# A change to a kernel

A Trainium2 kernel in raw Bass. Each change is traced through the code before it is run; then its result is given, and at the end why.

## The inputs

From the reference program:

~~~python
D_MODEL = 1024
BATCH = 1
SEQ = 256
DEPTH = 2
N_EVEN = (DEPTH + 1) // 2
N_ODD = DEPTH // 2
CHUNK = 64
CONV_K = 4
LN_EPS = 1e-5
NORM_EPS = 1e-6
RET_H = 4
RET_DK = D_MODEL // 8
RET_DV = D_MODEL // 4
ROPE_BASE = 10000.0
ML_H = 4
ML_DK = D_MODEL // 8
ML_DV = D_MODEL // 4
GLA_H = 4
GLA_DK = D_MODEL // 8
GLA_DV = D_MODEL // 4
GLA_RANK = 16
GLA_TAU = 16.0
SSD_HEADDIM = 64
SSD_DINNER = D_MODEL
SSD_H = SSD_DINNER // SSD_HEADDIM
SSD_GROUPS = 4
SSD_HPG = SSD_H // SSD_GROUPS
SSD_N = 128
N_EXPERTS = 16
N_EXPERT_GROUPS = 4
EXPERTS_PER_GROUP = N_EXPERTS // N_EXPERT_GROUPS
TOP_K = 2
GROUP_SCORE_TOPK = 2
D_FF = D_MODEL // 2
DEEPNORM_ALPHA = (2.0 * DEPTH) ** 0.25
DEEPNORM_BETA = (8.0 * DEPTH) ** -0.25
RET_SPLITS = (RET_H * RET_DK, RET_H * RET_DK, RET_H * RET_DV, RET_H * RET_DV)
ML_SPLITS = (ML_H * ML_DK, ML_H * ML_DK, ML_H * ML_DV, ML_H * ML_DV, ML_H, ML_H)
P_AB = sum(RET_SPLITS) + sum(ML_SPLITS)
MIX_AB = RET_H * RET_DV + ML_H * ML_DV
~~~

The reference program's inputs, by name, type and shape:

~~~text
x: float32 [1, 256, 1024]
positions: int32 [1, 256]
w_in_ab: float32 [1, 1024, 6152]
ret_norm_g: float32 [1, 1024]
ml_conv_w: float32 [1, 4, 1024]
ml_conv_b: float32 [1, 1024]
ml_b_i: float32 [1, 4]
ml_b_f: float32 [1, 4]
ml_norm_g: float32 [1, 1024]
w_out_ab: float32 [1, 2048, 1024]
w_in_cd: float32 [1, 1024, 6176]
gla_w_alpha: float32 [1, 16, 512]
gla_b_alpha: float32 [1, 512]
gla_norm_g: float32 [1, 1024]
ssd_conv_w: float32 [1, 4, 2048]
ssd_conv_b: float32 [1, 2048]
ssd_dt_bias: float32 [1, 16]
ssd_a_log: float32 [1, 16]
ssd_d: float32 [1, 16]
ssd_norm_g: float32 [1, 1024]
w_out_cd: float32 [1, 2048, 1024]
w_router: float32 [1024, 16]
b_router: float32 [16]
moe_w_gate: float32 [2, 16, 1024, 512]
moe_w_up: float32 [2, 16, 1024, 512]
moe_w_down: float32 [2, 16, 512, 1024]
ln_mix_g: float32 [2, 1024]
ln_mix_b: float32 [2, 1024]
ln_ffn_g: float32 [2, 1024]
ln_ffn_b: float32 [2, 1024]
~~~

## The kernel

This version passes the check below. Parts that the changes do not touch are left out, as marked.

~~~python
from contextlib import ExitStack
import numpy as np
import concourse.bass as bass
from concourse import mybir
F32 = mybir.dt.float32
I32 = mybir.dt.int32
ALU = mybir.AluOpType
ACT = mybir.ActivationFunctionType
AX = mybir.AxisListType
P = 128
SEQ = 256
TB = SEQ // P
D = 1024
KC = D // P
UNIT = 512
HEADS = 4
DK = 128
DV = 256
FF = 512
EXPERTS = 16
GROUPS = 4
PER_GROUP = EXPERTS // GROUPS
SSD_HEADS = 16
SSD_HD = 64
GLA_RANK = 16
MIX = 2048
CAUSAL = SEQ + P
# ... lines 28 to 49 left out
C_ID, C_CAP, C_MASK, C_DIST = 0, 128, 128 + CAUSAL, 128 + 2 * CAUSAL
# ... lines 51 to 54 left out
C_ALL = C_RES + P
# ... lines 56 to 64 left out
    half = np.arange(P) % (DK // 2)
# ... lines 66 to 86 left out
ROWS_CD = dict(norm=0, conv_w=16, conv_b=80, b_alpha=96, n=100)
def build(nc, a, out):
    with ExitStack() as ctx:
        def sb(name, shape, dt=F32):
            return ctx.enter_context(nc.sbuf_tensor(name, shape, dt))
        def sem(name):
            return ctx.enter_context(nc.semaphore(name))
        ctx.enter_context(nc.allow_non_contiguous_dma(reason="a few small parameter loads"))
        bank = [ctx.enter_context(nc.psum_tensor(f"bank{i}", [P, 512], F32)) for i in range(8)]
        ring = sb("ring", [P, RING, KC * UNIT])
        consts = sb("consts", [P, C_ALL])
        h = sb("h", [P, TB, D])
        hT = sb("hT", [P, KC, SEQ])
        feat = sb("feat", [P, 24, SEQ])
        tok = sb("tok", [P, 4, TB, D])
        yT = sb("yT", [P, MIX // P, SEQ])
# ... lines 103 to 105 left out
        cols_cd = sb("cols_cd", [P, ROWS_CD["n"]])
# ... lines 107 to 109 left out
        w_router = sb("w_router", [P, KC, EXPERTS])
        b_router = sb("b_router", [P, EXPERTS])
        ln_cols = sb("ln_cols", [P, 2, 2, KC])
        w_logit = sb("w_logit", [P, KC, SLOTS])
        logit_fix = sb("logit_fix", [P, 2, 2, EXPERTS])
        edge = sb("edge", [P, 2, HEADS])
        hits = sb("hits", [P, TB, 25])
# ... lines 117 to 123 stand in the diff
        gate_col = sb("gate_col", [P, 2, TB, 16])
        stat = sb("stat", [P, 8, 6])
        mv = sb("mv", [P, TB, 2])
        rstd = sb("rstd", [P, TB])
        rec = sb("rec", [P, TB])
        eps = sb("eps", [P, 2])
        route = sb("route", [P, 8, TB, EXPERTS])
# ... lines 131 to 136 left out
        cap = consts[:, C_CAP:C_CAP + CAUSAL]
# ... lines 138 to 141 left out
        all_ones = cmask[:, P:2 * P]
        trig = yT[:, 0:4, :].rearrange("p a t -> p (a t)").rearrange("p (a n) -> p a n", n=512)
        pos_i = yT[:, 4, :].bitcast(I32)
        pos_f = yT[:, 5, :]
        angle = yT[:, 6, :]
        turns = yT[:, 7:9, :]
        rot = yT[:, 10:14, :].rearrange("p a t -> p (a t)").rearrange("p (a n) -> p a n", n=512)
        bcum = yT[:, 8:12, :]
# ... lines 150 to 158 stand in the diff
        sil = flat(feat[:, 8:10, :])
        hid = flat(feat[:, 10:12, :])
        hid_t = flat(feat[:, 12:14, :]).rearrange("p (k n) -> p k n", n=P)
        ye = feat[:, 14:22, :].rearrange("p (t a) n -> p t (a n)", t=TB)
        selw = feat[:, 22, :].rearrange("p (t n) -> p t n", t=TB)
        selw_t = feat[:, 23, :].rearrange("p (t n) -> p t n", t=TB)
        sel = tok[:, 1, 0, :].rearrange("p (t e n) -> p t e n", t=TB, n=SLOTS)
# ... lines 166 to 180 left out
        ready = [sem(f"bank{i}_ready") for i in range(8)]
        stored = [sem(f"bank{i}_stored") for i in range(8)]
# ... lines 183 to 195 left out
        h_ready = sem("h_ready")
# ... lines 197 to 199 left out
        dec_arg = sem("dec_arg")
        dec_done = sem("dec_done")
        dec_used = sem("dec_used")
        prob_ready = sem("prob_ready")
# ... lines 204 to 208 left out
        gate_ok = sem("gate_ok")
        var_ready = sem("var_ready")
        rstd_ready = sem("rstd_ready")
        y_done = sem("y_done")
        kscale = sem("kscale")
        kexp = sem("kexp")
        kused = sem("kused")
# ... lines 216 to 221 stand in the diff
        rank_in = sem("rank_in")
        load_ready = sem("load_ready")
        class More:
            def __init__(self, layer):
# ... lines 226 to 231 left out
                self.slots = sem(f"more{layer}_slots")
                self.done = sem(f"more{layer}_done")
# ... lines 234 to 238 left out
            def claim(self, eng, i, b, k):
                if k:
                    eng.wait_ge(self.stored[b], i * MORE_USES[b] + k)
        uses = [0] * 8
        plan = {}
        def job(name, *banks):
            plan[name] = {b: uses[b] for b in banks}
            for b in banks:
                uses[b] += 1
        flip = [0]
        mores = [More(layer) for layer in range(2)]
        def pair_job(name):
            job(name, *((0, 1), (2, 3))[flip[0] % 2])
            flip[0] += 1
# ... lines 253 to 294 left out
        for hd in range(2):
            job(f"s_ret{hd}", 4 + hd % 2)
        pair_job("ab6")
        for hd in range(2):
            job(f"y_ret{hd}", 6 + hd % 2)
        for hd in range(2, 4):
            job(f"s_ret{hd}", 4 + hd % 2)
        pair_job("ab7")
        for hd in range(2, 4):
# ... lines 304 to 308 left out
        for hd in range(2):
            job(f"s_ml{hd}", 4 + hd % 2)
        pair_job("ab10")
        for hd in range(2):
            job(f"y_ml{hd}", 6 + hd % 2)
        for hd in range(2, 4):
            job(f"s_ml{hd}", 4 + hd % 2)
        pair_job("ab11")
        for hd in range(2, 4):
# ... lines 318 to 330 left out
        for n in range(2, 6):
            pair_job(f"cd{n}")
        for hd in range(2):
            job(f"s_gla{hd}", 4 + hd % 2)
        pair_job("cd6")
# ... lines 336 to 359 stand in the diff
        def wait_ready(eng, name, b):
            eng.wait_ge(ready[b], plan[name][b] + 1)
        def wait_stored(eng, name, b):
            eng.wait_ge(stored[b], plan[name][b] + 1)
        def unit_no(layer, n):
# ... lines 365 to 371 stand in the diff
                name = ("ab", "cd")[layer] + str(u)
                b = max(plan[name])
                return ready[b], plan[name][b] + 1
            if u < LAYER_UNITS - 1:
# ... lines 376 to 389 left out
        par_list = [
# ... lines 391 to 405 left out
            (tail_cd[:, :, GLA_RANK:],
             a["w_in_cd"][0, :, CD_TAIL_DT:CD_TAIL_DT + SSD_HEADS].rearrange("(k p) n -> p k n", p=P)),
            (w_alpha[:, :], a["gla_w_alpha"][0]),
            (w_router[:, :, :], a["w_router"].rearrange("(p k) n -> p k n", p=P)),
            (b_router[:, :], a["b_router"].rearrange("(o n) -> o n", o=1).to_broadcast([P, EXPERTS])),
            (ln_cols[:, :, 0, :], a["ln_mix_g"].rearrange("l (p k) -> p l k", p=P)),
            (ln_cols[:, :, 1, :], a["ln_mix_b"].rearrange("l (p k) -> p l k", p=P)),
            (ml_bias[:, 0:1], a["ml_b_i"].rearrange("o n -> n o")),
# ... lines 414 to 420 stand in the diff
        @block.sync
        def _(sp):
            def load(par, count):
                for dst, src in par:
                    sp.dma_start(dst, src).then_inc(count, 16)
            load(par_list[0:1], par_in)
            for b in range(TB):
                sp.dma_start(h[:, b, :], a["x"][0, b * P:(b + 1) * P, :]).then_inc(x_in, 16)
            load(par_list[1:PAR_FIRST], par_in)
            def stream(n, dst, src):
                if n >= RING:
                    sp.wait_ge(*freed(n - RING))
                half = dst.shape[1] // 2
                sp.dma_start(dst[:, 0:half, :], src[:, 0:half, :]).then_inc(ring_full[n % RING], 16)
                sp.dma_start(dst[:, half:, :], src[:, half:, :]).then_inc(ring_rest[n % RING], 16)
            def slot(n, k):
                return ring[:, n % RING, :].rearrange("p (k n) -> p k n", k=k)
            for layer, (units, w_out) in enumerate(((AB_UNITS, "w_out_ab"), (CD_UNITS, "w_out_cd"))):
# ... lines 439 to 453 left out
                def stream_two(n, k, src, half):
                    rows = slice(half * k // 2, (half + 1) * k // 2)
                    for e in range(2):
                        sp.wait_ge(*freed(n + e - RING, half))
                        sp.dma_start(slot(n + e, k)[:, rows, :], src[e][:, rows, :]) \
                            .then_inc((ring_full, ring_rest)[half][(n + e) % RING], 16)
                def stream_pair(i):
                    for j, (src, _, k) in list(enumerate(pair))[0::2]:
                        if i == PAIRS - 1 and j == 4:
                            for c in range(k):
                                for e in range(2):
                                    n = n0 + 6 * i + j + e
                                    sp.wait_ge(*freed(n - RING))
                                    sp.dma_start(slot(n, k)[:, c, :], src[layer, 2 * i + e, :, c, :]) \
                                        .then_inc(last_in[c], 16)
                        elif i != EARLY_PAIR or j >= EARLY:
                            for half in range(2):
                                stream_two(n0 + 6 * i + j, k, src[layer, 2 * i:2 * i + 2], half)
                def fetch_early(j, half):
                    unit = src_of_early[j]
# ... lines 474 to 494 stand in the diff
                fetch_early(0, 1)
                for i in range(1, PAIRS - 1):
                    stream_pair(i)
                sp.wait_ge(load_ready, layer + 1)
                load = sp.value_load(load_i[0:1, 0:1], min_val=0, max_val=P)
                with sp.If(load > SLOTS):
                    at = n0 + 6 * (PAIRS - 2)
                    for j in range(6):
                        sp.wait_ge(ring_full[(at + j) % RING], landed(at + j))
                        sp.wait_ge(ring_rest[(at + j) % RING], landed(at + j))
                    more = mores[layer]
                    with sp.Fori(0, PASSES - 1) as p:
                        with sp.Fori(0, QUADS) as i:
                            for half in range(2):
                                sp.wait_ge(more.slots, p * PAIRS + i * 2 + (half + 1))
# ... lines 510 to 513 left out
                    sp.wait_ge(more.slots, (PASSES - 1) * PAIRS + 1)
# ... lines 515 to 518 left out
            for b in range(TB):
                for q in range(2):
                    cols = slice(q * 512, (q + 1) * 512)
                    sp.wait_ge(row_ready, 2 * b + q + 1)
                    sp.dma_start(out[0, b * P:(b + 1) * P, cols], h[:, b, cols]).then_inc(out_done, 16)
            sp.wait_ge(out_done, 32 * TB)
        @block.gpsimd
        def _(pool):
            lns = [("ln_mix_g", "ln_mix_b", 0), ("ln_ffn_g", "ln_ffn_b", 0),
                   ("ln_mix_g", "ln_mix_b", 1), ("ln_ffn_g", "ln_ffn_b", 1)]
# ... lines 529 to 536 stand in the diff
        def _(pe):
            def claim(name, b):
                if plan[name][b]:
                    pe.wait_ge(stored[b], plan[name][b])
            def mm(o, l, r, start=True, stop=True):
                return nc.tensor.matmul(o, l, r, start=start, stop=stop)
# ... lines 543 to 555 left out
                for j in range(2):
                    for b in plan[f"{tag}{j}"]:
                        wait_stored(pe, f"{tag}{j}", b)
            def unit_in(n):
# ... lines 560 to 569 stand in the diff
                            if m == 0 and k == KC // 2:
                                rest_in(n)
                            last = mm(bank[b][:, (m % 2) * SEQ:(m % 2 + 1) * SEQ], columns(w, k, m), hT[:, k, :],
                                      k == 0, k == KC - 1)
                    last.then_inc(ready[b], 1)
            def token_unit(name, n, ts=range(TB), ks=range(KC)):
                unit_in(n)
                w = ring[:, n % RING, :].rearrange("p (k n) -> p k n", k=KC)
                for t in ts:
                    b = list(plan[name])[t]
                    for k in ks:
                        if k == 0:
                            claim(name, b)
                        if t == 0 and k == KC // 2:
                            rest_in(n)
                        last = mm(bank[b][:, :], hT[:, k, t * P:(t + 1) * P], w[:, k, :], k == 0, k == KC - 1)
                        if k == KC - 1:
                            last.then_inc(ready[b], 1)
            plain = lambda w, k, m: w[:, k, m * P:(m + 1) * P]
            pairs = lambda w, k, m: w[:, k, (m // 2) * SEQ + m % 2:(m // 2 + 1) * SEQ:2]
            def weights_out(layer, u, t, ks=range(4), halves=range(2), done=False):
# ... lines 591 to 607 left out
            def y_turn(layer, n):
                name = f"yturn{layer}_{n}"
                if layer and n < 2:
                    wait_stored(pe, "y_gla3", first_of("y_gla3"))
                else:
                    pe.wait_ge(y_done, 8 * layer + (4, 4, 2 + 4 * (1 - layer), 4 + 4 * (1 - layer))[n])
                src = tok[:, 1 if n < 2 else 3, :, :]
                for q, b in enumerate(plan[name]):
                    claim(name, b)
                    for k in range(2):
                        c = (4 * n + 2 * q + k) % 8
                        for t in range(TB):
                            last = nc.tensor.transpose(bank[b][:, k * SEQ + t * P:k * SEQ + (t + 1) * P],
                                                       src[:, t, c * P:(c + 1) * P], ident)
                    last.then_inc(ready[b], 1)
            def values(name, b, n_prob, v, start_cols=0, width=DV, n_heads=1, den=None, tell=True, slots=None):
                for t in range(TB):
                    for j in range(t + 1):
                        lhs = slots[:, t * P:(t + 1) * P] if j == 0 else slots[:, SEQ:SEQ + P]
                        last = mm(bank[b][:, t * DV + start_cols:t * DV + start_cols + width], lhs, v(j),
                                  j == 0, j == t)
                return last
# ... lines 630 to 703 left out
            def y_ret(hd):
# ... lines 705 to 711 left out
                values("", b, 0, lambda j: tok[:, 0, j, hd * DV:(hd + 1) * DV],
                       slots=prob[:, hd % 2, :]).then_inc(ready[b], 1)
# ... lines 714 to 721 left out
            def y_ml(hd):
# ... lines 723 to 729 left out
                slots = prob[:, hd % 2, :]
# ... lines 731 to 761 left out
            def turned(layer, parts):
                for n in parts:
                    for b in plan[f"yturn{layer}_{n}"]:
                        wait_stored(pe, f"yturn{layer}_{n}", b)
# ... lines 766 to 854 left out
            def experts(layer):
# ... lines 856 to 913 left out
                for i in range(QUADS):
# ... lines 915 to 923 left out
                    for pair in range(2):
                        at = 2 * i + pair
                        rows = lambda k, e: slots_of(xg[i % 2][:, k, :], pair, e)
# ... lines 927 to 965 left out
            def more_experts(layer, it, i):
# ... lines 967 to 984 left out
                for pair in range(2):
                    rows = lambda k, e: slots_of(xg[0][:, k, :], pair, e)
# ... lines 987 to 1003 left out
                    nc.tensor.matmul(bank[4][:, 0:1], zero_row, consts[0:1, 0:1], start=False, stop=False,
                                     skip_group_check=True).then_inc(w.slots, 1)
# ... lines 1006 to 1011 left out
            def overflow(layer, pending):
# ... lines 1013 to 1016 left out
                with pe.If(load > SLOTS):
                    pending()
                    nc.tensor.matmul(bank[4][:, 0:1], zero_row, consts[0:1, 0:1], start=False, stop=False,
                                     skip_group_check=True).then_inc(more.slots, 1)
# ... lines 1021 to 1059 left out
            pe.wait_ge(gate_ok, 2)
# ... lines 1061 to 1077 left out
            def y_gla(hd):
                b = first_of(f"y_gla{hd}")
                claim(f"y_gla{hd}", b)
                wait_stored(pe, f"s_gla{hd}", first_of(f"s_gla{hd}"))
                if hd == 0:
                    for u in (2, 3):
                        for bb in plan[f"cd{u}"]:
                            wait_stored(pe, f"cd{u}", bb)
                values("", b, 0, lambda j: tok[:, 0, j, hd * DV:(hd + 1) * DV],
                       slots=prob[:, hd % 2, :]).then_inc(ready[b], 1)
# ... lines 1088 to 1092 left out
            token_unit("cd4", unit_no(1, 4), (0,))
            y_gla(1)
            token_unit("cd4", unit_no(1, 4), (1,))
            s_gla(2)
            token_unit("cd5", unit_no(1, 5), (0,))
            s_gla(3)
# ... lines 1099 to 1112 stand in the diff
                for q, b in enumerate(plan[f"xs_turn{n}"]):
                    claim(f"xs_turn{n}", b)
                    t, c0 = n // 2, 4 * (n % 2) + 2 * q
                    for c in range(2):
# ... lines 1117 to 1165 stand in the diff
            turn_z(1, 0)
            weights_out(1, 3, 1, ks=(0, 1), halves=(0,))
            router(1, 0)
            weights_out(1, 3, 1, ks=(2, 3), halves=(0,))
            logits(1, 0)
            weights_out(1, 2, 1, halves=(1,), done=True)
# ... lines 1172 to 1177 left out
        def _(act):
            steps = [0]
            roots = [0]
            def step(ins):
                ins.then_inc(act_step, 1)
                steps[0] += 1
            def settle():
                act.wait_ge(act_step, steps[0])
            def fn(o, i, f, **kw):
                return nc.scalar.activation(o, i, f, **kw)
# ... lines 1188 to 1194 left out
            def token_unit(name, f, ts=range(TB)):
                i, half = tok_sets[name]
                for t in ts:
                    b = list(plan[name])[t]
                    wait_ready(act, name, b)
                    fn(tok[:, i, t, half * 512:(half + 1) * 512], bank[b][:, :], f).then_inc(stored[b], 1)
            def root(e, src, t=None):
                roots[0] += 1
                if not t:
                    act.preload_act_table_set("natural_log_exp_and_others")
                act.wait_ge(var_ready, roots[0])
                r = slice(0, TB) if t is None else slice(t, t + 1)
                step(fn(rstd[:, r], src[:, r], ACT.Ln, bias=eps[:, e:e + 1]))
                settle()
                fn(rstd[:, r], rstd[:, r], ACT.Exp, scale=-0.5).then_inc(rstd_ready, 1)
            def y_turns(layer, cols, parts):
                for n in parts:
                    b = list(plan[f"yturn{layer}_{n}"])[1]
                    wait_ready(act, f"yturn{layer}_{n}", b)
                    for k in range(2):
                        c = 4 * n + 2 + k
                        ins = fn(yT[:, c, :], bank[b][:, k * SEQ:(k + 1) * SEQ], ACT.Copy, scale=cols[:, c:c + 1])
                        step(ins) if k == 0 else ins.then_inc(stored[b], 1)
            def conv_unit(name, first, cols, w0, b0, tile0, n_done):
                for m in range(4):
                    b = list(plan[name])[m // 2]
                    wait_ready(act, name, b)
                    fn(feat[:, first + m, :], bank[b][:, (m % 2) * SEQ:(m % 2 + 1) * SEQ], ACT.Identity,
                       scale=cols[:, w0 + tile0 + m:w0 + tile0 + m + 1],
                       bias=cols[:, b0 + tile0 + m:b0 + tile0 + m + 1]).then_inc(conv_first, 1)
# ... lines 1225 to 1232 left out
            fn(trig[:, 0, 0:SEQ], turns[:, 0, :], ACT.Sin).then_inc(trig_done, 1)
            fn(trig[:, 0, SEQ:512], turns[:, 1, :], ACT.Sin).then_inc(trig_done, 1)
# ... lines 1235 to 1291 left out
            def moe(layer):
# ... lines 1293 to 1334 left out
                for i in range(QUADS):
# ... lines 1336 to 1341 left out
                    for pair in range(2):
                        wait_ready(act, f"gate{layer}_{i}{pair}", 2)
                        fn(sil, bank[2][:, :], ACT.Silu).then_inc(stored[2], 1)
                        wait_ready(act, f"hid{layer}_{i}{pair}", 0)
                        fn(flat(hid_t), bank[0][:, :], ACT.Copy).then_inc(stored[0], 1)
# ... lines 1347 to 1354 left out
            for t in range(TB):
                b = list(plan[f"ffn_turn{t}"])[1]
                wait_ready(act, f"ffn_turn{t}", b)
                for k in range(4):
                    g, c = ROWS_AB["ln_g"] + 4 + k, ROWS_AB["ln_b"] + 4 + k
                    ins = fn(hT[:, 4 + k, t * P:(t + 1) * P], bank[b][:, k * P:(k + 1) * P], ACT.Identity,
                             scale=cols_ab[:, g:g + 1], bias=cols_ab[:, c:c + 1])
# ... lines 1362 to 1368 left out
            fn(ssd_par[:, 1:2], ssd_par[:, 1:2], ACT.Exp).then_inc(gate_b, 1)
# ... lines 1370 to 1372 left out
            fn(flat(gtmp), flat(gtmp), ACT.Ln, bias=1.0).then_inc(gate_b, 1)
            def gla_head(hd):
                act.wait_ge(dec_arg, hd + 1)
                fn(dec[:, hd, 0:SEQ], dec[:, hd, 0:SEQ], ACT.Exp, scale=1.0 / GLA_TAU).then_inc(dec_done, 1)
                fn(dec[:, hd, SEQ:], bcum[:, hd, P:], ACT.Exp, scale=1.0 / GLA_TAU,
                   bias=edge[:, 1, hd:hd + 1]).then_inc(kexp, 1)
                fn(k_far[:, hd % 2, :], bcum[:, hd, 0:P], ACT.Exp, scale=-1.0 / GLA_TAU,
                   bias=edge[:, 0, hd:hd + 1]).then_inc(kexp, 1)
                if hd:
                    wait_ready(act, f"s_gla{hd - 1}", first_of(f"s_gla{hd - 1}"))
                for i in range(SEQ // GLA_BLOCK):
                    s, k = i // 4 * P, 8 * hd + i
                    fn(k_blocks[:, i, :], bcum[:, hd, s:s + P], ACT.Exp, scale=-1.0 / GLA_TAU,
                       bias=gate_col[:, 0, :, :].rearrange("p a b -> p (a b)")[:, k:k + 1]).then_inc(kexp, 1)
# ... lines 1387 to 1393 left out
            token_unit("cd4", ACT.Silu)
            root(1, mv[:, :, 1])
            root(1, mv[:, :, 1])
            gla_head(3)
            token_unit("cd5", ACT.Silu)
            root(1, mv[:, :, 1])
# ... lines 1400 to 1421 stand in the diff
            V = nc.vector
            steps = [0]
            roots = [0]
            lns = [0]
            def step(ins):
                ins.then_inc(dve_step, 1)
                steps[0] += 1
            def settle():
                dve.wait_ge(dve_step, steps[0])
            def link(ins):
                step(ins)
                settle()
# ... lines 1434 to 1474 left out
            def rotate(name, first):
                for q, b in enumerate(plan[name]):
# ... lines 1477 to 1486 left out
                    V.tensor_tensor(feat[:, first + 2 * q:first + 2 * q + 2, :], two(rot[:, 0, :]),
                                    two(rot[:, 1, :]), ALU.add).then_inc(rot_ready, 1)
# ... lines 1489 to 1513 left out
            def logit_weights(layer):
                wide = lambda x: x.rearrange("p (k o) -> p k o", o=1).to_broadcast([P, KC, EXPERTS])
# ... lines 1516 to 1527 left out
            def decay_args(name, heads, buf, n0):
                for q, b in enumerate(plan[name]):
                    wait_ready(dve, name, b)
                    for r in (2 * q, 2 * q + 1):
                        for j in range(2):
                            ins = V.scalar_tensor_tensor(
                                out=buf(r)[:, j * SEQ:j * SEQ + SEQ - j * P],
                                in0=bank[b][:, (r % 2) * SEQ + j * P:(r % 2 + 1) * SEQ],
                                scalar=heads(r, j), in1=cap[:, j * SEQ:j * SEQ + SEQ - j * P],
                                op0=ALU.add, op1=ALU.min)
                            if j == 0:
                                step(ins)
                            else:
                                ins.then_inc(stored[b] if r % 2 else dec_arg, 1)
# ... lines 1542 to 1561 left out
            def wait_root():
                roots[0] += 1
                dve.wait_ge(rstd_ready, roots[0])
                dve.wait_ge(var_ready, roots[0])
            def decayed(s_name, b, n_prob, scale, factor, n_dec):
                wait_ready(dve, s_name, b)
                dve.wait_ge(dec_done, n_dec) if n_dec else None
                return V.scalar_tensor_tensor(out=prob[:, n_prob % 2, :], in0=bank[b][:, 0:CAUSAL], scalar=scale,
                                              in1=factor, op0=ALU.mult, op1=ALU.mult)
# ... lines 1571 to 1596 left out
            def taps(name, first, cols, w0, n_tiles, tile0, n_done):
                for m in range(4):
                    b = list(plan[name])[m // 2]
                    dve.wait_ge(conv_first, n_done + m + 1)
                    for back in (1, 2, 3):
                        o = feat[:, first + m, back:SEQ]
                        c = w0 + (3 - back) * n_tiles + tile0 + m
                        ins = V.scalar_tensor_tensor(
                            out=o, in0=bank[b][:, (m % 2) * SEQ:(m % 2 + 1) * SEQ - back],
                            scalar=cols[:, c:c + 1], in1=o, op0=ALU.mult, op1=ALU.add)
                        link(ins) if back < 3 else ins.then_inc(conv_sum, 1)
# ... lines 1608 to 1613 left out
            def y_turns(layer, cols, parts):
                for n in parts:
                    b = list(plan[f"yturn{layer}_{n}"])[0]
                    wait_ready(dve, f"yturn{layer}_{n}", b)
                    for k in range(2):
                        c = 4 * n + k
                        ins = V.tensor_scalar(yT[:, c, :], bank[b][:, k * SEQ:(k + 1) * SEQ], cols[:, c:c + 1], None,
                                              ALU.mult)
                        step(ins) if k == 0 else ins.then_inc(stored[b], 1)
# ... lines 1623 to 1913 left out
            def gla_head(hd):
                blocks = lambda x: x.rearrange("p (i c) -> p i c", c=GLA_BLOCK)
                V.tensor_tensor(blocks(dec[:, hd, 0:SEQ]), blocks(bcum[:, hd, :]),
                                bcum[:, hd, GLA_MID::GLA_BLOCK].rearrange("p (i o) -> p i o", o=1)
                                .to_broadcast([P, SEQ // GLA_BLOCK, GLA_BLOCK]), ALU.subtract).then_inc(dec_arg, 1)
# ... lines 1919 to 1922 left out
                dve.wait_ge(dec_done, 8 + hd + 1)
# ... lines 1924 to 1931 left out
            def p_gla(hd):
                b = first_of(f"s_gla{hd}")
                if hd > 1:
                    wait_ready(dve, f"y_gla{hd - 2}", first_of(f"y_gla{hd - 2}"))
                decayed(f"s_gla{hd}", b, hd, QK_SCALE, cmask, 0).then_inc(stored[b], 1)
            def square_mean(src):
                for t in range(TB):
                    link(V.bn_stats(stat[:, t, :], src(t)))
                    link(V.bn_aggr(mv[:, t, :], stat[:, t, :]))
                link(V.tensor_tensor(mv[:, :, 0], mv[:, :, 0], mv[:, :, 0], ALU.mult))
                V.tensor_tensor(mv[:, :, 1], mv[:, :, 1], mv[:, :, 0], ALU.add).then_inc(var_ready, 1)
            def y_gla(hd):
# ... lines 1944 to 1948 left out
                for bb in plan["cd4" if hd < 2 else "cd5"]:
                    wait_stored(dve, "cd4" if hd < 2 else "cd5", bb)
                for t in range(TB):
# ... lines 1952 to 1954 left out
                    ins.then_inc(stored[b], 1) if t else step(ins)
            cw = ROWS_CD["conv_w"]
# ... lines 1957 to 1964 left out
            gla_head(3)
            p_gla(3)
            y_gla(2)
# ... lines 1968 to 1975 stand in the diff
                    wait_ready(dve, f"xs_turn{n}", b)
                    t, c0 = n // 2, 4 * (n % 2) + 2 * q
                    heads = lambda x: x.rearrange("p (n d) -> p n d", d=SSD_HD)
# ... lines 1979 to 2021 stand in the diff
                wait_root()
                for q in range(2):
                    b, cols = 4 + 2 * t + q, slice(q * 512, (q + 1) * 512)
                    V.scalar_tensor_tensor(out=h[:, t, cols], in0=bank[b][:, :], scalar=mv[:, t, 0:1],
                                           in1=lnp[:, 0, cols], op0=ALU.subtract, op1=ALU.mult).then_inc(stored[b], 1)
                for q in range(2):
                    cols = slice(q * 512, (q + 1) * 512)
                    wait_stored(dve, "ffn1", 4 + 2 * t + q)
                    V.scalar_tensor_tensor(out=h[:, t, cols], in0=h[:, t, cols], scalar=rstd[:, t:t + 1],
                                           in1=lnp[:, 1, cols], op0=ALU.mult, op1=ALU.add).then_inc(row_ready, 1)
# ... lines 2032 to 2052 left out
~~~

## The check

Each version is built for the chip and then run in the instruction-level simulator with its race detector on. The run must end, and the outputs must be finite and agree with the reference within bounds. A version can fail by a data race, a semaphore race, a deadlock, NaN or inf, wrong values, a read of memory that it has not written, or a refusal by the build. The simulator fills memory that was never written with NaN and refuses most reads of bytes that still belong to an earlier tile.

## Change 1, to the kernel above

~~~diff
--- before.py
+++ after.py
@@ -117,7 +117,7 @@
         low = sb("low", [P, TB])
         ml_bias = sb("ml_bias", [HEADS, 2])
         ssd_par = sb("ssd_par", [SSD_HEADS, 2])
-        ssd_d = sb("ssd_d", [P, SSD_HEADS])
+        ssd_d = sb("ssd_d", [P, KC])
         prob = sb("prob", [P, 2, CAUSAL])
         gate_row = sb("gate_row", [16, 5, SEQ])
         ones_col = sb("ones_col", [P, 1])
@@ -150,9 +150,15 @@
         gtmp = yT[:, 12:16, :]
         k_blocks = gtmp.rearrange("p a t -> p (a t)").rearrange("p (i s) -> p i s", s=P)
         k_far = yT[:, 6, :].rearrange("p (h s) -> p h s", s=P)
-        xdt = yT[:, 8:16, :].rearrange("p a t -> p (a t)").rearrange("p (b n) -> p b n", b=TB)
+        xdt = tok[:, 0, :, :]
         dec = yT[:, 0:6, :].rearrange("p a t -> p (a t)").rearrange("p (r n) -> p r n", n=CAUSAL)
-        ssd_dec = feat[:, 0:6, :].rearrange("p a t -> p (a t)").rearrange("p (r n) -> p r n", n=CAUSAL)
+        by_head = lambda x: x.rearrange("p a t -> p (a t)").rearrange("p (r n) -> p r n", n=CAUSAL)
+        ssd_dec = (by_head(feat[:, 0:6, :]), tok[:, 1, :, :].rearrange("p a t -> p (a t)")[:, 0:4 * CAUSAL]
+                   .rearrange("p (r n) -> p r n", n=CAUSAL))
+        inv_rms = feat[:, 6:8, :]
+        cum_rows = tok[:, 2, :, :].rearrange("p a t -> p (a t)").rearrange("p (r n) -> p r n", n=SEQ)
+        z_rows = tok[:, 3, :, :].rearrange("p a t -> p (a t)").rearrange("p (r n) -> p r n", n=SEQ)
+        cum_out = nc.dram_tensor("cum_out", (SSD_HEADS, SEQ), F32, kind="Internal").ap()
         mlexp = feat[:, 16:22, :].rearrange("p a t -> p (a t)").rearrange("p (r n) -> p r n", n=CAUSAL)
         flat = lambda x: x.rearrange("p a t -> p (a t)")
         xg = (feat[:, 0:8, :], hT)
@@ -216,6 +222,13 @@
         r_exp = sem("r_exp")
         r_arg = sem("r_arg")
         fix_in = sem("fix_in")
+        cum_stored = sem("cum_stored")
+        cum_in = sem("cum_in")
+        cum_used = sem("cum_used")
+        sq_arg = sem("sq_arg")
+        sq_ready = sem("sq_ready")
+        rms_ready = sem("rms_ready")
+        y_cols = sem("y_cols")
         fix_ready = sem("fix_ready")
         sel_ready = sem("sel_ready")
         selw_ready = sem("selw_ready")
@@ -336,24 +349,25 @@
         for hd in range(2):
             job(f"y_gla{hd}", 6 + hd % 2)
         pair_job("cd7")
+        pair_job("yturn1_0")
+        pair_job("yturn1_1")
         for hd in range(2, 4):
             job(f"s_gla{hd}", 4 + hd % 2)
         pair_job("cd8")
         for hd in range(2, 4):
             job(f"y_gla{hd}", 6 + hd % 2)
+        for n in range(2):
+            job(f"xs_turn{n}", 4 + 2 * n, 5 + 2 * n)
+        for n in (2, 3):
+            pair_job(f"xs_turn{n}")
         for n in range(9, 12):
             pair_job(f"cd{n}")
-        pair_job("yturn1_0")
-        pair_job("yturn1_1")
-        for n in range(4):
-            pair_job(f"xs_turn{n}")
         job("mix1", 0, 1, 2, 3)
         for g in range(GROUPS):
-            job(f"cum{g}", 4, 5)
-            job(f"s_ssd{g}", 6)
-            job(f"y_ssd{g}", 7)
-        job("yturn1_2", 4, 5)
-        job("yturn1_3", 6, 7)
+            job(f"s_ssd{g}", 4 + g % 2)
+            job(f"y_ssd{g}", 6 + g % 2)
+        for g in range(GROUPS):
+            job(f"sq_ssd{g}", 4 + g % 2)
         moe_jobs(1)
         def first_of(name):
             return min(plan[name])
@@ -365,7 +379,7 @@
             return layer * (LAYER_UNITS + MOE_UNITS) + n
         tok_sets = {"ab2": (0, 0), "ab3": (0, 1), "ab4": (1, 0), "ab5": (1, 1), "ab8": (2, 0), "ab9": (2, 1),
                     "ab10": (3, 0), "ab11": (3, 1), "cd2": (0, 0), "cd3": (0, 1), "cd4": (1, 0), "cd5": (1, 1),
-                    "cd10": (3, 0), "cd11": (3, 1)}
+                    }
         def freed(n, half=1):
             layer, u = divmod(n, LAYER_UNITS + MOE_UNITS)
             if u < 12:
@@ -414,7 +428,8 @@
             (ml_bias[:, 1:2], a["ml_b_f"].rearrange("o n -> n o")),
             (ssd_par[:, 0:1], a["ssd_dt_bias"].rearrange("o n -> n o")),
             (ssd_par[:, 1:2], a["ssd_a_log"].rearrange("o n -> n o")),
-            (ssd_d[:, :], a["ssd_d"].to_broadcast([P, SSD_HEADS])),
+            (ssd_d[0:SSD_HD, :], a["ssd_d"][:, 0::2].to_broadcast([SSD_HD, KC])),
+            (ssd_d[SSD_HD:, :], a["ssd_d"][:, 1::2].to_broadcast([SSD_HD, KC])),
         ]
         PAR_FIRST = 13
         block = ctx.enter_context(nc.Block())
@@ -474,21 +489,20 @@
                     sp.dma_start(early[j][half], unit[:, half * (KC // 2):(half + 1) * (KC // 2), :]) \
                         .then_inc(early_in, 16)
                 src_of_early = [gate[layer, 2 * EARLY_PAIR + e] for e in range(EARLY)]
-                y_last, turn_last = ("y_ret3", "y_gla3")[layer], f"yturn{layer}_3"
+                y_last = ("y_ret3", "y_ssd3")[layer]
                 for half in range(2):
                     stream_two(n0, KC, gate[layer, 0:2], half)
                 sp.wait_ge(ready[first_of(y_last)], plan[y_last][first_of(y_last)] + 1)
                 fetch_early(1, 0)
                 if layer == 0:
-                    sp.wait_ge(ready[max(plan[turn_last])], plan[turn_last][max(plan[turn_last])] + 1)
-                    fetch_early(1, 1)
+                    sp.wait_ge(ready[max(plan["yturn0_3"])], plan["yturn0_3"][max(plan["yturn0_3"])] + 1)
+                else:
+                    sp.wait_ge(sq_arg, KC)
+                fetch_early(1, 1)
                 for half in range(2):
                     stream_two(n0 + 2, KC, up[layer, 0:2], half)
                 sp.wait_ge(out_used, layer * (OUT_UNITS - 1) + 2)
                 fetch_early(0, 0)
-                if layer == 1:
-                    sp.wait_ge(ready[max(plan[turn_last])], plan[turn_last][max(plan[turn_last])] + 1)
-                    fetch_early(1, 1)
                 for half in range(2):
                     stream_two(n0 + 4, FF // P, down[layer, 0:2], half)
                 sp.wait_ge(ready[3], plan[f"mix{layer}"][3] + 1)
@@ -529,8 +543,20 @@
             for n, (g, b, l) in enumerate(lns):
                 if n % 2:
                     pool.wait_ge(h_ready, TB * n)
+                elif n == 0:
+                    pool.wait_ge(y_done, 8)
                 else:
-                    pool.wait_ge(y_done, (8, 0, 12)[n])
+                    pool.wait_ge(gate_ok, 2)
+                    pool.dma_start(cum_out, gate_row[0:SSD_HEADS, 3, :]).then_inc(cum_stored, 16)
+                    pool.wait_ge(cum_stored, 16)
+                    pool.wait_ge(h_ready, 2 * TB)
+                    for half in range(2):
+                        if half:
+                            pool.wait_ge(cum_used, 1)
+                        rows = cum_out[half * KC:(half + 1) * KC, :].rearrange("(o h) t -> o (h t)", o=1)
+                        pool.dma_start(cum_rows.rearrange("p r n -> p (r n)"), rows.to_broadcast([P, KC * SEQ])) \
+                            .then_inc(cum_in, 16)
+                    pool.wait_ge(cum_used, 2)
                 pool.dma_start(lnp[:, 0, :], a[g][l:l + 1, :].to_broadcast([P, D])).then_inc(ln_in, 16)
                 pool.dma_start(lnp[:, 1, :], a[b][l:l + 1, :].to_broadcast([P, D])).then_inc(ln_in, 16)
         @block.tensor
@@ -560,10 +586,11 @@
                 pe.wait_ge(ring_full[n % RING], landed(n))
             def rest_in(n):
                 pe.wait_ge(ring_rest[n % RING], landed(n))
-            def feature_unit(name, n, columns):
+            def feature_unit(name, n, columns, qs=range(2)):
                 unit_in(n)
                 w = ring[:, n % RING, :].rearrange("p (k n) -> p k n", k=KC)
-                for q, b in enumerate(plan[name]):
+                for q in qs:
+                    b = list(plan[name])[q]
                     claim(name, b)
                     for m in (2 * q, 2 * q + 1):
                         for k in range(KC):
@@ -1099,14 +1126,12 @@
             y_gla(2)
             token_unit("cd5", unit_no(1, 5), (1,))
             y_gla(3)
-            for u in range(6, 9):
-                feature_unit(f"cd{u}", unit_no(1, u), plain)
-            feature_unit("cd9", unit_no(1, 9), plain)
-            for u in (10, 11):
-                token_unit(f"cd{u}", unit_no(1, u))
+            feature_unit("cd6", unit_no(1, 6), plain)
+            feature_unit("cd7", unit_no(1, 7), plain)
             y_turn(1, 0)
             y_turn(1, 1)
-            for u in range(6, 10):
+            feature_unit("cd8", unit_no(1, 8), plain)
+            for u in (6, 7):
                 for bb in plan[f"cd{u}"]:
                     wait_stored(pe, f"cd{u}", bb)
             for n in range(4):
@@ -1117,49 +1142,67 @@
                         last = nc.tensor.transpose(bank[b][:, c * P:(c + 1) * P],
                                                    feat[:, 8 + c0 + c, t * P:(t + 1) * P], ident)
                     last.then_inc(ready[b], 1)
-            for g in range(GROUPS):
-                for q, b in enumerate(plan[f"cum{g}"]):
-                    claim(f"cum{g}", b)
-                    for r in (2 * q, 2 * q + 1):
-                        hd = 4 * g + r
-                        last = mm(bank[b][:, (r % 2) * SEQ:(r % 2 + 1) * SEQ],
-                                  consts[0:16, C_ID + hd:C_ID + hd + 1].to_broadcast([16, P]),
-                                  gate_row[0:16, 3, :])
-                    last.then_inc(ready[b], 1)
+            feature_unit("cd9", unit_no(1, 9), plain)
+            def s_ssd(g):
                 b = first_of(f"s_ssd{g}")
                 claim(f"s_ssd{g}", b)
+                if g == 0:
+                    for u in (8, 9):
+                        for bb in plan[f"cd{u}"]:
+                            wait_stored(pe, f"cd{u}", bb)
                 score_group(b, feat[:, 16 + g, :], feat[:, 20 + g, :], full).then_inc(ready[b], 1)
-                if g == 1:
-                    turned(1, (0, 1))
-                if g == 1:
-                    weights_out(1, 0, 0)
-                elif g == 2:
-                    weights_out(1, 1, 0)
-                elif g == 3:
-                    weights_out(1, 0, 1, done=True)
+            def y_ssd(g):
                 b = first_of(f"y_ssd{g}")
                 claim(f"y_ssd{g}", b)
                 if g == 0:
                     for n in range(4):
                         for bb in plan[f"xs_turn{n}"]:
                             wait_stored(pe, f"xs_turn{n}", bb)
-                for r in range(4):
-                    hd = 4 * g + r
-                    if r < 3:
-                        pe.wait_ge(prob_ready, HEADS + 3 * g + r + 1)
+                for c in range(2):
+                    if c == 0:
+                        pe.wait_ge(prob_ready, HEADS + g + 1)
                     else:
                         wait_stored(pe, f"s_ssd{g}", first_of(f"s_ssd{g}"))
-                    last = values("", b, 0, lambda j: xdt[:, j, hd * SSD_HD:(hd + 1) * SSD_HD],
-                                  start_cols=r * SSD_HD, width=SSD_HD, slots=prob[:, hd % 2, :])
-                    if r < 3:
-                        last.then_inc(kused, 1)
+                    for j in range(2):
+                        for e in range(2):
+                            hd = 4 * g + 2 * c + e
+                            probs = ssd_dec[g % 2][:, 2 * c + e, j * SEQ:j * SEQ + SEQ - j * P]
+                            last = nc.tensor.matmul(
+                                bank[b][e * SSD_HD:(e + 1) * SSD_HD, c * SEQ + j * P:(c + 1) * SEQ],
+                                xdt[:, j, hd * SSD_HD:(hd + 1) * SSD_HD], probs, start=j == 0, stop=j == 1,
+                                skip_group_check=True)
                 last.then_inc(ready[b], 1)
-            y_turn(1, 2)
+            def sq_ssd(g):
+                b = first_of(f"sq_ssd{g}")
+                claim(f"sq_ssd{g}", b)
+                pe.wait_ge(sq_ready, 2 * g + 2)
+                for c in range(2):
+                    last = mm(bank[b][:, 0:SEQ], all_ones, yT[:, KC + 2 * g + c, :], c == 0, c == 1)
+                last.then_inc(ready[b], 1)
+            feature_unit("cd10", unit_no(1, 10), plain, (0,))
+            s_ssd(0)
+            s_ssd(1)
+            feature_unit("cd10", unit_no(1, 10), plain, (1,))
+            y_ssd(0)
+            feature_unit("cd11", unit_no(1, 11), plain, (0,))
+            y_ssd(1)
+            s_ssd(2)
+            s_ssd(3)
+            feature_unit("cd11", unit_no(1, 11), plain, (1,))
+            turned(1, (0, 1))
+            weights_out(1, 0, 0)
+            y_ssd(2)
+            weights_out(1, 1, 0)
+            y_ssd(3)
+            sq_ssd(0)
+            sq_ssd(1)
+            weights_out(1, 0, 1, done=True)
+            sq_ssd(2)
+            sq_ssd(3)
             weights_out(1, 1, 1, done=True)
-            y_turn(1, 3)
-            turned(1, (2,))
+            pe.wait_ge(y_cols, 4)
             weights_out(1, 2, 0)
-            turned(1, (3,))
+            pe.wait_ge(y_cols, 8)
             for half in range(2):
                 weights_out(1, 3, 0, halves=(half,))
             weights_out(1, 2, 1, halves=(0,))
@@ -1400,22 +1443,45 @@
             root(1, mv[:, :, 1])
             conv_unit("cd6", 8, cols_cd, ROWS_CD["conv_w"] + 48, ROWS_CD["conv_b"], 0, 8)
             conv_unit("cd7", 12, cols_cd, ROWS_CD["conv_w"] + 48, ROWS_CD["conv_b"], 4, 12)
+            y_turns(1, cols_cd, (0, 1))
+            def ssd_exps(g):
+                for r in range(4):
+                    act.wait_ge(dec_arg, HEADS + 4 * g + r + 1)
+                    fn(ssd_dec[g % 2][:, r, :], ssd_dec[g % 2][:, r, :], ACT.Exp).then_inc(dec_done, 1)
+            def z_unit(name, first):
+                for q, b in enumerate(plan[name]):
+                    wait_ready(act, name, b)
+                    fn(z_rows[:, first + 2 * q:first + 2 * q + 2, :].rearrange("p r n -> p (r n)"), bank[b][:, :],
+                       ACT.Silu).then_inc(stored[b], 1)
+            def squares(g):
+                for c in range(2):
+                    act.wait_ge(sq_arg, 2 * g + c + 1)
+                    fn(yT[:, KC + 2 * g + c, :], feat[:, KC + 2 * g + c, :], ACT.Square).then_inc(sq_ready, 1)
+            def norm_rows(g):
+                b = first_of(f"sq_ssd{g}")
+                if g > 1:
+                    act.wait_ge(y_cols, 2 * (g - 1))
+                wait_ready(act, f"sq_ssd{g}", b)
+                fn(inv_rms[:, g % 2, :], bank[b][:, 0:SEQ], ACT.Ln, scale=1.0 / (2 * P), bias=eps[:, 1:2]) \
+                    .then_inc(stored[b], 1)
+                wait_stored(act, f"sq_ssd{g}", b)
+                fn(inv_rms[:, g % 2, :], inv_rms[:, g % 2, :], ACT.Exp, scale=-0.5).then_inc(rms_ready, 1)
             conv_unit("cd8", 16, cols_cd, ROWS_CD["conv_w"] + 48, ROWS_CD["conv_b"], 8, 16)
+            ssd_exps(0)
             conv_unit("cd9", 20, cols_cd, ROWS_CD["conv_w"] + 48, ROWS_CD["conv_b"], 12, 20)
-            for u in (10, 11):
-                token_unit(f"cd{u}", ACT.Silu)
-            y_turns(1, cols_cd, (0, 1))
-            act.preload_act_table_set("natural_log_exp_and_others")
-            for g in range(GROUPS):
-                for r in range(4):
-                    if r % 2:
-                        b = list(plan[f"cum{g}"])[r // 2]
-                        wait_stored(act, f"cum{g}", b)
-                    else:
-                        act.wait_ge(dec_arg, HEADS + 2 * g + r // 2 + 1)
-                    fn(ssd_dec[:, r, :], ssd_dec[:, r, :], ACT.Exp).then_inc(dec_done, 1)
-                root(1, mv[:, :, 1])
-            y_turns(1, cols_cd, (2, 3))
+            ssd_exps(1)
+            z_unit("cd10", 0)
+            z_unit("cd11", 4)
+            squares(0)
+            squares(1)
+            ssd_exps(2)
+            ssd_exps(3)
+            norm_rows(0)
+            norm_rows(1)
+            squares(2)
+            squares(3)
+            norm_rows(2)
+            norm_rows(3)
             moe(1)
         @block.vector
         def _(dve):
@@ -1968,8 +2034,6 @@
             y_gla(3)
             taps("cd6", 8, cols_cd, cw, 16, 0, 8)
             taps("cd7", 12, cols_cd, cw, 16, 4, 12)
-            taps("cd8", 16, cols_cd, cw, 16, 8, 16)
-            taps("cd9", 20, cols_cd, cw, 16, 12, 20)
             y_turns(1, cols_cd, (0, 1))
             for n in range(4):
                 for q, b in enumerate(plan[f"xs_turn{n}"]):
@@ -1979,43 +2043,68 @@
                     nh = 2 * P // SSD_HD
                     h0 = c0 * P // SSD_HD
                     wide = lambda x: x.rearrange("p (n o) -> p n o", o=1).to_broadcast([P, nh, SSD_HD])
-                    link(V.tensor_tensor(heads(tok[:, 2, t, c0 * P:(c0 + 2) * P]), heads(bank[b][:, 0:2 * P]),
-                                         wide(ssd_d[:, h0:h0 + nh]), ALU.mult))
                     V.tensor_tensor(heads(xdt[:, t, c0 * P:(c0 + 2) * P]), heads(bank[b][:, 0:2 * P]),
                                     wide(gate_col[:, 1, t, h0:h0 + nh]), ALU.mult).then_inc(stored[b], 1)
+            def ssd_args(g):
+                dve.wait_ge(cum_in, 16 * (g // 2 + 1))
+                for r in range(4):
+                    for j in range(2):
+                        ins = V.scalar_tensor_tensor(
+                            out=ssd_dec[g % 2][:, r, j * SEQ:j * SEQ + SEQ - j * P],
+                            in0=cum_rows[:, 4 * (g % 2) + r, j * P:SEQ], scalar=route[:, 5, j, 4 * g + r:4 * g + r + 1],
+                            in1=cap[:, j * SEQ:j * SEQ + SEQ - j * P], op0=ALU.add, op1=ALU.min)
+                        if j:
+                            ins.then_inc(dec_arg, 1)
+                if g % 2:
+                    dve.wait_ge(dec_arg, HEADS + 4 * g + 4)
+                    V.tensor_copy(low[:, 0:1], ones_col[:, :]).then_inc(cum_used, 1)
+            def ssd_probs(g):
+                b = first_of(f"s_ssd{g}")
+                wait_ready(dve, f"s_ssd{g}", b)
+                for r in range(4):
+                    dve.wait_ge(dec_done, 12 + 4 * g + r + 1)
+                    probs = ssd_dec[g % 2][:, r, :]
+                    ins = V.tensor_tensor(probs, bank[b][:, 0:CAUSAL], probs, ALU.mult)
+                    if r % 2:
+                        ins.then_inc(prob_ready if r == 1 else stored[b], 1)
+            def ssd_gate(g):
+                b = first_of(f"y_ssd{g}")
+                wait_ready(dve, f"y_ssd{g}", b)
+                for c in range(2):
+                    x = feat[:, KC + 2 * g + c, :]
+                    ins = V.scalar_tensor_tensor(out=x, in0=x, scalar=ssd_d[:, 2 * g + c:2 * g + c + 1],
+                                                 in1=bank[b][:, c * SEQ:(c + 1) * SEQ], op0=ALU.mult, op1=ALU.add)
+                    step(ins) if c == 0 else ins.then_inc(stored[b], 1)
+                wait_stored(dve, f"y_ssd{g}", b)
+                settle()
+                bz = list(plan[f"cd{10 + g // 2}"])[g % 2]
+                wait_stored(dve, f"cd{10 + g // 2}", bz)
+                for c in range(2):
+                    x = feat[:, KC + 2 * g + c, :]
+                    V.tensor_tensor(x, x, z_rows[:, 2 * g + c, :], ALU.mult).then_inc(sq_arg, 1)
+            def ssd_norm(g):
+                dve.wait_ge(rms_ready, g + 1)
+                dve.wait_ge(sq_arg, 2 * g + 2)
+                for c in range(2):
+                    k = KC + 2 * g + c
+                    V.scalar_tensor_tensor(out=yT[:, k, :], in0=feat[:, k, :], scalar=cols_cd[:, k:k + 1],
+                                           in1=inv_rms[:, g % 2, :], op0=ALU.mult, op1=ALU.mult).then_inc(y_cols, 1)
+            ssd_args(0)
+            taps("cd8", 16, cols_cd, cw, 16, 8, 16)
+            ssd_args(1)
+            taps("cd9", 20, cols_cd, cw, 16, 12, 20)
+            ssd_probs(0)
+            ssd_probs(1)
+            ssd_gate(0)
+            ssd_args(2)
+            ssd_gate(1)
+            ssd_args(3)
+            ssd_probs(2)
+            ssd_probs(3)
+            ssd_gate(2)
+            ssd_gate(3)
             for g in range(GROUPS):
-                decay_args(f"cum{g}", lambda r, j: route[:, 5, j, 4 * g + r:4 * g + r + 1],
-                           lambda r: ssd_dec[:, r, :], 0)
-                sbk, yb = first_of(f"s_ssd{g}"), first_of(f"y_ssd{g}")
-                for r in range(4):
-                    hd = 4 * g + r
-                    if r >= 2:
-                        dve.wait_ge(kused, 3 * g + r - 1)
-                    elif g:
-                        dve.wait_ge(kused, 3 * g)
-                        wait_ready(dve, f"y_ssd{g - 1}", first_of(f"y_ssd{g - 1}"))
-                    ins = decayed(f"s_ssd{g}", sbk, hd, 1.0, ssd_dec[:, r, :], 12 + hd + 1)
-                    ins.then_inc(prob_ready if r < 3 else stored[sbk], 1)
-                wait_ready(dve, f"y_ssd{g}", yb)
-                cols = slice(g * DV, (g + 1) * DV)
-                if g == 0:
-                    for u in (10, 11):
-                        for bb in plan[f"cd{u}"]:
-                            wait_stored(dve, f"cd{u}", bb)
-                for t in range(TB):
-                    ins = V.tensor_tensor(tok[:, 2, t, cols], bank[yb][:, t * DV:(t + 1) * DV],
-                                          tok[:, 2, t, cols], ALU.add)
-                    ins.then_inc(stored[yb], 1) if t else step(ins)
-                wait_stored(dve, f"y_ssd{g}", yb)
-                for t in range(TB):
-                    link(V.tensor_tensor(tok[:, 3, t, cols], tok[:, 3, t, cols], tok[:, 2, t, cols], ALU.mult))
-                square_mean(lambda t: tok[:, 3, t, cols])
-                wait_root()
-                for t in range(TB):
-                    ins = V.tensor_scalar(tok[:, 3, t, cols], tok[:, 3, t, cols], rstd[:, t:t + 1], None, ALU.mult)
-                    link(ins) if t == 0 else ins.then_inc(y_done, 1)
-                dve.wait_ge(y_done, 8 + g + 1)
-            y_turns(1, cols_cd, (2, 3))
+                ssd_norm(g)
             moe(1)
             dve.wait_ge(ln_in, 128)
             def last_norm(t):
~~~

### Trace

1. The hunks, in order.
- `ssd_d` becomes [P, KC].
- `xdt` moves to `tok[:, 0]`. `ssd_dec` becomes a pair (feat 0:6, and 1536 columns of `tok[:, 1]`). `inv_rms` is feat 6:8, `cum_rows` is tok 2, `z_rows` is tok 3, `cum_out` is in DRAM.
- Seven semaphores are added.
- The bank plan changes: `yturn1_0/1` come earlier, `xs_turn0/1` take banks 4-7, `xs_turn2/3` are pair jobs before cd9, and the cum jobs go. `s_ssd`, `y_ssd` and `sq_ssd` get two banks each.
- `tok_sets` loses cd10 and cd11.
- The `ssd_d` loads split into even and odd heads.
- The SP early fetches wait on `y_ssd3` and `sq_arg`.
- Pool stores and broadcasts the cum rows.
- `feature_unit` gains `qs`. The PE, ACT and DVE sequences for layer 1 are reordered.

2. `ssd_d`: two DMAs fill partitions 0:64 (even heads) and 64:128 (odd heads), 8 columns each. In `y_ssd`, head 4g+2c+e lands on partitions 64e.., so column 2g+c holds heads 2(2g+c)+e. The values match, and every byte is written.

3. `cum_rows` in tok 2: could layer 0 still be using it? Pool waits `gate_ok` 2, then `cum_stored` 16, then `h_ready` 2*TB = 4, the count for two norms. The second half waits `cum_used` 1, which DVE gives after `ssd_args(1)` and a wait on `dec_arg` 4+4+4 = 12. The full 16 increments of the store arrive before the read back. This ordering holds.

4. `xdt` in tok 0: does `y_gla` still read V there? DVE writes `xdt` after `wait_ready(... xs_turn{n})`. The PE issues those transposes after `y_gla(3)`, and by the Trainium skill (TensorE page) matmuls complete in program order. The V reads are therefore over. The same wait covers the `tok[:, 1]` reads of `y_turn(1, 0)` and `y_turn(1, 1)`, before `ssd_args(1)` writes there.

5. The SP change: `early[1][0]` waits for `y_ssd3` ready, so the last `xdt` read is done. The address behind `early` is in lines left out. `sq_arg` 8 comes after the last `z_rows` read and after `ssd_args(3)` in DVE order, so tok 3 would be free.

6. The bank plan. Call the pair cd6 takes A and the other B. `pair_job` alternates:
- cd6 A, cd7 B
- yturn1_0 A, yturn1_1 B
- cd8 A
- xs_turn2 B, xs_turn3 A
- cd9 B, cd10 A, cd11 B

The direct jobs `s_gla`, `y_gla`, `xs_turn0` (4, 5) and `xs_turn1` (6, 7) do not move `flip`. PE issues in the same order: cd6, cd7, y_turn 0, y_turn 1, cd8, xs_turn 0..3, cd9, cd10. The order of uses per bank agrees with the plan.

7. Are the claims met? `claim` waits `stored[b] >= plan[name][b]`, so all earlier uses of b must be stored.
- y_turn 0 on A needs cd6 stored. DVE runs `taps("cd6")` and `taps("cd7")` before `y_turns`, and ACT runs `conv_unit("cd6")` and `conv_unit("cd7")` before its own. This is met.
- cd8 on A needs yturn1_0 stored by ACT and DVE. Both reach `y_turns` with nothing pending, so this is met.
- xs_turn0 and xs_turn1 claim banks 4-7 after `s_gla` and `y_gla`. DVE has stored these by then.
- xs_turn2 on B needs yturn1_1 stored, which is met.
- xs_turn3 on A needs cd8 stored on both of its banks. With cd8 at use number u on bank b, the plan value for xs_turn3 is u+1, which only the cd8 store can supply.

8. Who stores cd8, and when? On ACT, `conv_unit("cd8")` first does the Identity pass and increments `conv_first`. DVE `taps` then reads `bank[b]` for taps 1, 2 and 3 and increments `conv_sum`. The lines with the final store are left out. Could that store come before the taps? The taps read the bank itself, and `s_ssd(0)` takes `wait_stored(pe, "cd8", bb)` as proof that feat 16:20 is final. So the store of cd8 must follow its taps.

9. Where does DVE run those taps? The diff removes `taps("cd8", ...)` and `taps("cd9", ...)` from before `y_turns` and puts `taps("cd8", ...)` after the whole loop `for n in range(4)` over `xs_turn{n}` and after `ssd_args(0)`. For n = 0, 1, 2 the loop advances. For n = 3 it executes `wait_ready(dve, "xs_turn3", b)`.

10. The cycle: PE at `claim("xs_turn3", b)` waits for cd8 stored. cd8 stored waits for DVE `taps("cd8")`. DVE is held at `wait_ready` for `xs_turn3`, whose increment is on the transposes behind that PE claim. ACT can do the first pass of cd8 but cannot supply the sums. No other engine increments these banks' `stored`. Does the parity rest on an unseen line? Every job from cd8 to xs_turn3 is printed, and two flips return to the same pair whatever the starting parity.

11. Other places, briefly. `y_ssd` writes partitions e*64..e*64+63. Each half group starts with j = 0 over all 256 columns, and j = 1 adds to columns 128:256. The c = 1 start clears the bits of its bank on its quadrants only after the c = 0 group has ended, so nothing is lost. `sq_ssd` on banks 4 and 5 follows `s_ssd` 2 and 3. `norm_rows(2)` waits `y_cols` 2, supplied by `ssd_norm(0)`. These close, and they lie beyond the stop point.

12. Weighing: no earlier race appears in the printed lines. The cycle of steps 7 to 10 does not depend on timing. PE stops at xs_turn3, DVE at the same job, ACT behind cd8's sums, and SP and Pool then run dry. The expected result is a run that never ends.

Verdict before the run: it deadlocks (chance of passing: 4 in 100).

### Result

The version deadlocked.

~~~text
DeadlockException: Deadlock detected!
simulate(): machine quiescent with 37 timeline(s) still parked — deadlock:
  core 0 I-2936: parked on SemWait { wait: SyncWait { sync_type: semaphore, id: 108, ant_name: Some("bank0_stored"), wait_mode: sem_ge_imm, wait_value: Some(31), wait_reg: None }, receive_overhead_ns: 29 }
  core 0 I-464: parked on SemWait { wait: SyncWait { sync_type: semaphore, id: 103, ant_name: Some("bank3_ready"), wait_mode: sem_ge_imm, wait_value: Some(36), wait_reg: None }, receive_overhead_ns: 0 }
  core 0 I-4863: parked on SemWait { wait: SyncWait { sync_type: semaphore, id: 152, ant_name: Some("conv_sum"), wait_mode: sem_ge_imm, wait_value: Some(17), wait_reg: None }, receive_overhead_ns: 8 }
[cut]
~~~

## Trying a fix

Steps 7 to 10 found this cycle. `bank0_stored` at 31 fits the PE claim for `xs_turn3`, and `conv_sum` at 17 is the first tile of cd8 (16 + 1), awaited by ACT. `bank3_ready` at 36 is likely SP waiting for a ring slot. The list is cut. The repair must run cd8's taps after `y_turns` but before DVE waits for `xs_turn3`.

~~~diff
--- before.py
+++ after.py
@@ -2036,4 +2036,5 @@
             taps("cd7", 12, cols_cd, cw, 16, 4, 12)
             y_turns(1, cols_cd, (0, 1))
+            taps("cd8", 16, cols_cd, cw, 16, 8, 16)
             for n in range(4):
                 for q, b in enumerate(plan[f"xs_turn{n}"]):
@@ -2091,5 +2092,4 @@
                                            in1=inv_rms[:, g % 2, :], op0=ALU.mult, op1=ALU.mult).then_inc(y_cols, 1)
             ssd_args(0)
-            taps("cd8", 16, cols_cd, cw, 16, 8, 16)
             ssd_args(1)
             taps("cd9", 20, cols_cd, cw, 16, 12, 20)
~~~

PE issues cd8 before every `xs_turn` job and needs only `yturn1_0` stored, which DVE and ACT now both supply before cd8's taps. ACT can then store cd8, so the `xs_turn3` claim passes. No count or plan changes. The cd9, cd10 and cd11 claims also close in the printed order. The remaining risk is a second fault in code never reached before: reuse of tok and feat tiles, the early fetches, or the half-array products of `y_ssd`. Chance of passing: 77 in 100.

The patched version passed the check.

The pass confirms that the early taps break the cycle; it was not run on a chip. It cures the fault without a new wait. The taps now also stand ahead of `xs_turn0` to `xs_turn2` on DVE; ahead of `xs_turn3` alone would break the cycle. "must run" is too strong: cd8 behind the `xs_turn` jobs would do. "needs only `yturn1_0` stored" omits `unit_in` and `rest_in`. "awaited by ACT" guessed at left-out lines.

## Why change 1 failed

An engine runs its waits in code order, so work that a bank's release needs must not stand behind a wait for that bank's next job. Before the change DVE ran cd8's taps ahead of `y_turns` and of the whole `xs_turn` loop, and that order let the claims on the banks pass. The hang page of the Trainium skill lists unsatisfiable waits as a cause of hangs, so a chip would hang too; not run.

The trace in hindsight. Steps 7 and 9 decided it, and both hold. Step 8 inferred the final store of cd8 from left-out lines, and step 10's "No other engine increments these banks' `stored`" rests on the same lines. The message's waits fit both but do not print who does the store. Step 5 left the address of `early` open, and the result does not settle it. The patched version shows that the later `y_ssd` and `sq_ssd` order passes in the simulator, as step 11 expected.

To carry over. When a change reassigns PSUM banks or moves the consumer of one job later on its engine, list each bank's previous user. Check that its store does not depend on work that the storing chain's engines reach only after the new job.
